# A change to a kernel

A Trainium2 kernel in raw Bass. Each change is traced through the code before it is run; then its result is given, and at the end why.

## The inputs

From the reference program:

~~~python
D_MODEL = 1024
BATCH = 1
SEQ = 512
DEPTH = 1
CHUNK = 64
EPS = 1e-6
POOL_WINDOWS = (2, 4, 8, 16)
POOL_WIDTH = D_MODEL
POOL_GROUP = POOL_WIDTH // len(POOL_WINDOWS)
LRU_WIDTH = D_MODEL
LRU_BLOCKS = 16
LRU_BLOCK = LRU_WIDTH // LRU_BLOCKS
CONV_WIDTH = 4
LRU_C = 8.0
SB_HEADS = 8
SB_HEAD_DIM = 128
SB_WIDTH = SB_HEADS * SB_HEAD_DIM
Q_BLOCK = 128
N_BRANCH = 3
IN_COLS = POOL_WIDTH + LRU_WIDTH + 3 * SB_WIDTH + N_BRANCH * D_MODEL
D_FF = ((8 * D_MODEL + 3 * 256 - 1) // (3 * 256)) * 256
DEPTH_2 = 2
HEAD_DIM = 64
MOBA_HEADS = 8
MOBA_BLOCK = 256
MOBA_TOPK = 3
MOBA_QCHUNK = 16
DIFF_HEADS = 4
DIFF_HEAD_DIM = 64
DIL_HEADS = 8
DIL_CONFIGS = ((128, 1), (512, 4), (2048, 16))
DIL_BLOCK = 128
MLA_HEADS = 4
MLA_Q_RANK = 256
MLA_KV_RANK = 128
MLA_NOPE_DIM = 128
MLA_ROPE_DIM = 64
MLA_V_DIM = 128
ROPE_THETA = 10000.0
REL_BUCKETS = 32
REL_MAX_DIST = 1024
N_BIAS_HEADS = MOBA_HEADS + DIFF_HEADS + DIL_HEADS
D_FF_2 = 2816
CONV_WIDTH_2 = 3
NEG = -1e30
def setup_inputs(seed=0):
    out = dict(first_inputs(seed))
    for name, value in second_inputs(seed + 1).items():
        if name != "x":
            out[name + "_2"] = value
    return out
def setup_inputs(seed=0):
    import zlib
    import numpy as np
    out = dict(_drawn_inputs(seed))
    spreads = {}
    factors = {'norm_mix': 3.035,
     'b_gate': 8.0,
     'b_rg': 8.0,
     'b_ig': 8.0,
     'q_norm': 8.0,
     'k_norm': 8.0,
     'norm_ffn': 3.776,
     'even_norm1_2': 4.173,
     'diff_subln_2': 5.131,
     'odd_norm1_2': 8.0,
     'mla_q_norm_2': 8.0,
     'mla_kv_norm_2': 8.0,
     'ffn_norm_2': 3.43,
     'ffn_conv_b_2': 4.972}
    for name, (base, spread) in spreads.items():
        noise = np.random.default_rng([zlib.crc32(name.encode()), seed]).standard_normal(out[name].shape)
        drawn = base * np.exp(spread * noise) if base else spread * noise
        out[name] = __import__('jax').numpy.asarray(drawn.astype(out[name].dtype))
    for name, factor in factors.items():
        out[name] = (out[name] * factor).astype(out[name].dtype)
    return out
~~~

## The kernel

This version passes the check below. Parts that the changes do not touch are left out, as marked.

~~~python
from contextlib import ExitStack
import math
import numpy as np
import concourse.bass as bass
from concourse import mybir
F32 = mybir.dt.float32
F32R = mybir.dt.float32r
ALU = mybir.AluOpType
ACT = mybir.ActivationFunctionType
AX = mybir.AxisListType
P = 128
S = 512
D = 1024
KT = D // P
NB = S // P
FF = 2816
FT = FF // P
HALF = FT // 2
EPS = 1e-6
CHUNK = KT * 2 * P
# ... lines 21 to 26 left out
PIECES = 4
# ... lines 28 to 38 left out
STAGES = [("qk", 8, 0), ("v", 4, 0), ("mix", len(MIX), 0), ("out", 4, 0), ("ffn0", FT, 0), ("down0", 16, 1),
          ("eqk", 4, 0), ("ev", 4, 0), ("mq", 4, 0), ("eout", 4, 0), ("ffn1", FT, 0), ("down1", 16, 1),
          ("oqk", 6, 0), ("ov", 2, 0), ("mla", 2, 0), ("oout", 4, 0), ("ffn2", FT, 0), ("down2", 16, 1)]
BASE, WHERE, COUNT = {}, {}, {name: count for name, count, _ in STAGES}
_n, _in = 0, [0, 0]
for _name, _count, _kind in STAGES:
    BASE[_name], WHERE[_name] = _n, _in[_kind]
    _n, _in[_kind] = _n + _count, _in[_kind] + _count
CHUNKS = _n
MAIN, DOWNS = _in
UNITS = [(kind, n, u) for kind, pairs in (("diff", 4), ("moba", 4), ("dil", 4), ("mla", 2)) for n in range(pairs)
         for u in range(2)]
# ... lines 51 to 62 stand in the diff
_at = 0
for _name, _k in [("norm_mix", 8), ("b_gate", 24), ("pool_scale", 8), ("conv_w", 32), ("conv_b", 8), ("b_rg", 8),
                  ("b_ig", 8), ("lru_lambda", 8), ("qk_norm", 16), ("norm_ffn", 8), ("even_norm", 8),
                  ("odd_norm", 8), ("mla_q_norm", 2), ("mla_kv_norm", 1), ("ffn_norm", 16), ("final", 8),
                  ("ffn_b", 2 * FT), ("ffn_w", 6 * FT), ("subln", 8), ("one_scale", 16), ("even_scale", 16),
                  ("odd_scale", 12), ("subln_factor", 8), ("edge", 64), ("eps", 1)]:
# ... lines 69 to 71 left out
def program(nc, wmain, wdown, xin, cols_in, mats_in, rg_in, rope_in, onehot_in, add_in, rel_in, lam_in, out, table):
# ... lines 73 to 98 left out
        return place(name, shape, dt, at=arena + int(tile * T))
    ah = over("act_high", [P, FT, S], 0, F32R)
    al = over("act_low", [P, FT, S], FT, F32R)
    qk = over("qk", [P, 16, S], 0)
    vt = over("v_tokens", [P, NB, D], 16)
# ... lines 104 to 132 left out
    bt = over("bias", [P, 2, S], 40)
    rope = over("rope", [P, 2, S], 42)
    mla_qk = place("mla_qk", [P, KT, S], at=mla_qk_at)
# ... lines 136 to 142 left out
    YT = {("eout", 0): 4, ("eout", 1): 0, ("oout", 0): 0, ("oout", 1): 4}
# ... lines 144 to 154 left out
    dss = small[:, 24:40].rearrange("p (q h) -> p q h", q=NB)
# ... lines 156 to 164 left out
    with ExitStack() as ctx:
        names = {}
        def sem(name):
            if name not in names:
                names[name] = ctx.enter_context(nc.semaphore(name))
            return names[name]
        bank = [ctx.enter_context(nc.psum_tensor(f"bank{b}", [P, S], F32)) for b in range(8)]
        raw_landed = [sem("raw_landed_0"), sem("raw_landed_1")]
        high_ready, low_ready = sem("high_ready"), sem("low_ready")
# ... lines 174 to 186 left out
        def repeat(eng, rounds, steps=None, per=0):
# ... lines 188 to 190 left out
            first = steps.n if steps else 0
# ... lines 192 to 198 left out
        def col(name, k, n=1):
            if type(k) is int:
                return cols[:, COLS[name] + k:COLS[name] + k + n]
            return cols[:, bass.ds(k + COLS[name], n)]
# ... lines 203 to 217 left out
        def _(sp_):
            def stream(name, count, down):
                source, width = (wdown, DOWN) if down else (wmain, CHUNK)
                n0, at = BASE[name], WHERE[name]
                def load(i, c):
                    if n0 + c >= 2:
                        sp_.wait_ge(low_ready, i * (2 * PIECES) + PIECES * (n0 + c - 1))
# ... lines 225 to 232 left out
            first, second = slice(0, CHUNK // 2), slice(CHUNK // 2, CHUNK)
            def load_x(n):
                sp_.dma_start(xT[:, 2 * n:2 * n + 2, :], xin[:, 2 * n:2 * n + 2, :]).then_inc(x_landed[n], 16)
            sp_.dma_start(raw[:, 0, first], wmain[0, :, first]).then_inc(begin_landed[0], 16)
# ... lines 237 to 242 left out
            sp_.dma_start(raw[:, 1, first], wmain[1, :, first]).then_inc(begin_landed[1], 16)
# ... lines 244 to 251 left out
            for h, tokens in enumerate(token_halves):
                for t in range(0, KT, 2):
                    sp_.wait_ge(sem("final_ready"), KT * h + t + 2)
                    sp_.dma_start(out[:, t:t + 2, tokens], qk[:, t:t + 2, tokens]).then_inc(out_stored, 16)
            sp_.wait_ge(out_stored, 16 * KT)
        @block.tensor
        def _(pe):
# ... lines 259 to 272 left out
            def piece(i, n, p):
                pe.wait_ge(low_ready, i * PIECES + (PIECES * n + p + 1))
# ... lines 275 to 336 left out
            def paired(name, chunks, x0, x1, ready, read0, read1, free_after, x0_ready=None, x1_ready=None,
# ... lines 338 to 344 left out
                n0 = BASE[name]
# ... lines 346 to 361 left out
            def down(name, x, ready, read, free_after, x_ready, n):
# ... lines 363 to 365 left out
                n0 = BASE[name]
# ... lines 367 to 410 left out
            def scores(g, b):
                kind, m, u = UNITS[g]
                n = (b + 1) * P
                q = slice(b * P, n)
                if b == 0:
                    pe.wait_ge(sem("q_staged"), g + 1)
                    if kind == "mla":
# ... lines 418 to 422 left out
                if kind == "mla":
                    if g == MLA and b == 0:
                        spare_free(pe, ("uv", 2), ("uv", 3))
                        pe.wait_ge(sem("roped"), 3)
                    pe.matmul(target, qs[:, u, q], mla_qk[:, 4 + 2 * m + u, 0:n], start=True, stop=False)
                    last = pe.matmul(target, gs[:, u, q], qk[:, 11, 0:n], start=False, stop=True)
                else:
                    k = {"moba": 4, "diff": 12, "dil": 4}[kind] + m
                    last = pe.matmul(target, qs[:, u, q], qk[:, k, 0:n], start=True, stop=True)
# ... lines 432 to 439 left out
            def values(g, b):
                kind, m, u = UNITS[g]
                pe.wait_ge(sem("pt_odd" if b % 2 else "pt_even"), 2 * g + b // 2 + 1)
                if b == 0 and g:
                    pe.wait_ge(sem("y_read"), g)
                dh, c = {"moba": (64, m * P + 64 * u), "dil": (64, m * P + 64 * u), "diff": (P, m * P + 4 * P),
                         "mla": (P, (4 + 2 * m + u) * P)}[kind]
                for k in range(b + 1):
# ... lines 448 to 457 stand in the diff
                        if g + 1 < end:
                            scores(g + 1, b)
                        if (g, b) != (first, 0):
                            fill(g, b)
                        if b:
                            values(g, b - 1)
                    values(g, NB - 1)
# ... lines 465 to 472 left out
            def moba_product(t, k):
                target = spare(("mq", t)) if k == 0 else spare_bank(("mq", t))
                if t % 2 == 0 and k % 2 == 0:
                    piece(0, BASE["mq"] + t // 2, k // 2)
# ... lines 477 to 479 left out
                    last.then_inc(sem("spare_ready"), 1)
            def out_product(name, half, t, k, target):
                n = 2 * half + t // 4
                if t % 4 == 0:
                    piece(0, BASE[name] + n, k)
# ... lines 485 to 494 left out
                    last.then_inc(sem("spare_ready"), 1)
            def rotate(n):
                if n:
                    spare_free(pe, ("uq", 3 + n))
                pe.matmul(spare(("rot", n)), small_rot, qk[:, 11 + n, :], start=True, stop=True)\
                  .then_inc(sem("spare_ready"), 1)
            def mla_query(j, k):
                if j == 4 and k == 0:
                    pe.wait_ge(sem("cl_ready"), 3)
                    chunk(0, BASE["mla"])
                last = products(spare(("uq", j)) if k == 0 else spare_bank(("uq", j)), weights(0, j, 2, 6 * P)[k:k + 1],
                                [(ch[k], cl[k])], start=k == 0, stop=k == 1)
                if k:
                    last.then_inc(sem("spare_ready"), 1)
            def mla_key(j):
                if j == 0:
                    chunk(0, BASE["mla"] + 1)
                products(spare(("uk", j)), weights(1, j, 1), [(ch[2], cl[2])]).then_inc(sem("spare_ready"), 1)
            def mla_value(b):
                tokens = slice(b * P, (b + 1) * P)
                products(spare(("uv", b)), [(ch[2][:, tokens], cl[2][:, tokens])],
                         [(wh[:, 1, 4 * P:8 * P], wl[:, 1, 4 * P:8 * P])]).then_inc(sem("spare_ready"), 1)
            def fill(g, b):
                if g < 7:
                    moba_product(g, 2 * b)
                    moba_product(g, 2 * b + 1)
                elif g < 9:
                    moba_product(7, 4 * (g - 7) + b)
                elif g == 9:
                    target = spare(("eturn", b))
                    pe.wait_ge(sem("y_token"), b + 1)
                    turn(target, 4 + b).then_inc(sem("spare_ready"), 1)
                elif g < DIL:
# ... lines 528 to 543 stand in the diff
                        pe.wait_ge(sem("y_read"), MLA)
                    turn(target, b).then_inc(sem("spare_ready"), 1)
                else:
                    t = 2 * (g - MLA - 1) + b // 2
                    first_half("oout", t, b % 2 * 2)
                    first_half("oout", t, b % 2 * 2 + 1)
            def project_out(name, ready, read, units, turned):
                first, heads = YT[name, 1], 2 if name == "eout" else 1
                pe.wait_ge(sem("s_read"), 4 * units)
                for h in range(4):
# ... lines 554 to 559 left out
                    turn(bank[TURN_BANK[h]], first + h).then_inc(sem("turned"), 1)
# ... lines 561 to 617 left out
            for i in range(2):
                for c in range(2):
                    w = [(wh[:, c, k * S:(k + 1) * S], wl[:, c, k * S:(k + 1) * S]) for k in range(KT // 2)]
                    x = acts(xh, xl, 4 * c, KT // 2)
                    for b in range(NB):
                        if c == 0 and i == 0:
                            pe.wait_ge(sem("qk_read"), 12 + b + 1)
                        elif c == 0:
                            pe.wait_ge(sem("v_read"), b + 1)
                        tokens = slice(b * P, (b + 1) * P)
                        last = products(bank[b][:, :], [(h[:, tokens], l[:, tokens]) for h, l in x], w,
                                        start=c == 0, stop=c == 1,
                                        arrive=None if b else (0, BASE["v"] + 2 * i + c, 1))
# ... lines 631 to 699 left out
            def lru_gates(t):
# ... lines 701 to 704 left out
                elif t == 1:
# ... lines 706 to 709 left out
                first = 2 + 4 * (t % 2)
                pe.matmul(bank[first][:, :], rga[:, t, :], xc[:, t % 2, :], start=True, stop=True)
                pe.matmul(bank[first + 1][:, :], rgb[:, t, :], xc[:, t % 2, :], start=True,
# ... lines 713 to 741 left out
            for t in range(KT):
                if t < 2:
                    pe.wait_ge(sem("lru_conv"), 3 * KT)
                elif t < 4:
# ... lines 746 to 749 left out
            def pool_product(n, c):
                for g in range(2):
                    f = 4 * c + 2 * g
                    piece(0, BASE["mix"] + n, g)
# ... lines 754 to 788 left out
                down(f"down{n}", acts(ah, al, 0, FT), "d_ready", "d_read", [("f_scaled", (n + 1) * (FT + 2))],
                     "f_low", n)
            ffn(0, 1)
            feature_major("eqk", 4, acts(xh, xl), "eqk_ready", "eqk_read", [], ("xl_ready", KT * 2), norm=2,
                          first=2)
# ... lines 794 to 801 stand in the diff
                          first=2)
            pe.wait_ge(sem("d_read"), 20)
            token_scales(4)
            def compressed_sums():
                for t in range(3):
                    pe.wait_ge(sem("c_square"), t + 1)
                    pe.matmul(bank[6 + t // 2][:, :], ones, tmpb[:, t % 2, :], start=t != 1,
# ... lines 809 to 817 stand in the diff
        def _(pool):
            def low(i, n, c, width=S):
                pool.wait_ge(high_ready, i + (n + 1))
                for p in range(PIECES):
                    part = slice(p * width, min((p + 1) * width, CHUNK if width == S else DOWN))
                    pool.tensor_tensor(wl[:, c, part], raw[:, c, part], wh[:, c, part].bitcast(F32),
                                       ALU.subtract).then_inc(low_ready, 1)
            def stage(name, count):
                n0 = BASE[name] + 2
                rounds = count // 2 - (1 if n0 + count > CHUNKS else 0)
                down = count // 2 - 1 if name.startswith("down") else 0
                if down:
                    for i in repeat(pool, down):
                        for c in range(2):
                            low(i * 2, n0 + c, c, 3 * P)
                if rounds > down:
                    for i in repeat(pool, rounds - down):
                        for c in range(2):
                            low(i * 2, n0 + 2 * down + c, c)
            def query(g):
                kind, n, u = UNITS[g]
# ... lines 839 to 841 left out
                if g == MOBA or kind == "moba" and u == 0:
                    spare_free(pool, ("mq", 2 * n))
                if g == MLA:
                    spare_free(pool, ("uq", 2), ("uq", 3))
                    pool.wait_ge(sem("roped"), 3)
                if kind == "mla":
                    pool.tensor_copy(gs[half, u, :], qk[half, n + 12, :]).then_inc(sem("rope_staged"), 1)
                    pool.wait_ge(sem("rope_staged"), 2 * n + u + 1)
                    pool.tensor_copy(qs[:, u, :], mla_qk[:, 2 * n + u, :]).then_inc(sem("q_staged"), 1)
                else:
                    first = {"moba": 0, "diff": 8, "dil": 0}[kind] + n
                    pool.tensor_copy(qs[half, u:u + 1, :], qk[half, first:first + 1, :]).then_inc(sem("q_staged"), 1)
# ... lines 854 to 856 left out
                row = {"moba": 2 * n + u, "diff": 8 + n, "dil": 12 + 2 * n + u, "mla": MASK_ROW}[kind]
# ... lines 858 to 861 left out
            def begin(g, lows, ready, ready_at, free, zeroed):
                pool.wait_ge(low_ready, PIECES * lows)
# ... lines 864 to 868 left out
                if g == DIL:
# ... lines 870 to 874 left out
            for c in range(2):
                for p in range(PIECES):
                    part = slice(p * S, (p + 1) * S)
                    pool.wait_ge(sem("begin_high") if p < 2 else high_ready, c + 1)
                    pool.tensor_tensor(wl[:, c, part], raw[:, c, part], wh[:, c, part].bitcast(F32), ALU.subtract)\
                        .then_inc(low_ready, 1)
            stage("qk", 8)
# ... lines 882 to 890 left out
            stage("eqk", 4)
            pool.wait_ge(table_stored, 16)
            begin(0, BASE["ev"] + 2, "eqk_read", 12, 10, 0)
            stage("ev", 4)
# ... lines 895 to 903 stand in the diff
            pool.wait_ge(sem("d_read"), 20)
            pool.dma_start(rope[:, :, :], rope_in).then_inc(sem("rope_landed"), 16)
            stage("oqk", 6)
            begin(DIL, BASE["ov"] + 2, "oqk_read", 16, 20, 2)
            stage("ov", 2)
# ... lines 909 to 917 stand in the diff
        @block.scalar
        def _(act):
            step = Steps(act, sem("act_step"))
            def refill(c, n, i=0, width=CHUNK):
# ... lines 922 to 926 left out
            def deviation(v):
                act.preload_act_table(ACT.Sqrt)
                act.wait_ge(sem("sums_ready"), v + 1)
                act.activation(tmpb[:, 1, :], bank[7][:, :], ACT.Sqrt, bias=col("eps", 0), scale=1.0 / D)\
                   .then_inc(sem("std_ready"), 1)
            def split_x(v, t, gain=None, g0=0, added=("x_ready", 0)):
                act.wait_ge(sem(added[0]), added[1] + t + 1)
                if gain:
                    act.activation(xh[:, t, :], xT[:, t, :], ACT.Copy, scale=col(gain, g0 + t))\
# ... lines 936 to 939 left out
            def refills(name, chunks, ready, per, last=False):
                n0 = BASE[name] + 2
# ... lines 942 to 945 left out
            def value_refills(name, chunks, ready):
                n0 = BASE[name] + 2
# ... lines 948 to 952 left out
            def projected_out(name, ready, read, v, gain, g0):
                for c in range(4):
                    act.wait_ge(sem(ready), 2 * c + 2)
                    refill(c % 2, BASE[name] + 2 + c)
                    split_x(v, 2 * c, gain, g0, (read, 4))
                    split_x(v, 2 * c + 1, gain, g0, (read, 4))
            def ffn(n, v, gain, g0):
                deviation(v)
                n0 = BASE[f"ffn{n}"] + 2
                act.preload_act_table(ACT.Gelu if n else ACT.Silu)
                for i in repeat(act, FT // 2):
                    for j in range(2):
# ... lines 965 to 967 left out
                        else:
                            k = (n - 1) * FT
                            act.activation(tmpa[:, j, :], gs[:, j, :], ACT.Identity,
                                           bias=col("ffn_b", i * 2 + (k + j)),
                                           scale=col("ffn_w", i * 2 + (3 * k + 2 * FT + j)))\
# ... lines 973 to 982 left out
                n0 = BASE[f"down{n}"] + 2
# ... lines 984 to 988 left out
            def last_deviations():
                act.preload_act_table(ACT.Sqrt)
                act.wait_ge(sem("square_added"), KT * 6 - 2)
                for h, tokens in enumerate(token_halves):
# ... lines 993 to 996 left out
                    act.activation(last_std[:, 2 * h:2 * h + 2], bank[3][:, 2 * h:2 * h + 2], ACT.Sqrt,
                                   bias=col("eps", 0), scale=1.0 / D).then_inc(sem("std_ready"), 1)
            def exponent(g, b):
                u, n = UNITS[g][2], (b + 1) * P
                act.wait_ge(sem("s_read"), 4 * g + b + 1)
                act.activation(tq[:, b, 0:n], tq[:, b, 0:n], ACT.Exp, bias=nm[:, u, b:b + 1], scale=-1.0,
# ... lines 1003 to 1009 left out
            def spare_refill(use, c, n, second):
                part = slice(CHUNK // 2, CHUNK) if second else slice(0, CHUNK // 2)
                if not second:
                    act.wait_ge(sem("spare_ready"), SPARE[use] + 1)
                    act.wait_ge(raw_landed[c], 16 * (n // 2 + 1))
                half = act.activation(wh[:, c, part], raw[:, c, part], ACT.Copy)
# ... lines 1016 to 1022 stand in the diff
                    for b in range(NB):
                        if b % 2 == 0:
                            copy_even(g, b)
# ... lines 1026 to 1037 stand in the diff
                elif g == 9:
                    spare_refill(("mq", 7), 1, BASE["mq"] + 5, second)
                elif g == 14:
                    spare_refill(("eout", 3), 0, BASE["eout"] + 2, second)
                elif g == 20:
                    spare_refill(("uq", 3), 0, BASE["mla"] + 2, second)
                elif g == 22:
                    spare_refill(("uv", 3), 1, BASE["mla"] + 3, second)
                elif g == 27:
                    spare_refill(("oout", 3), 0, BASE["oout"] + 2, second)
            def turn_high(name, half, t, source):
                act.activation(YS[name, half][0][t], source, ACT.Copy,
                               scale=col("subln" if name == "eout" else "one_scale", YT[name, half] + t))\
                   .then_inc(sem("turn_high"), 1)
            def mla_copy(use, target, **kw):
                act.wait_ge(sem("spare_ready"), SPARE[use] + 1)
                act.activation(target, spare_bank(use), ACT.Copy, **kw).then_inc(spare_read(use), 1)
            def spare_out(g, b):
                if g in (9, MLA):
                    name, use = ("eout", "eturn") if g == 9 else ("oout", "oturn")
                    act.wait_ge(sem("spare_ready"), SPARE[use, b] + 1)
# ... lines 1059 to 1072 stand in the diff
                    turn_high(name, 1, h, bank[TURN_BANK[h]][:, :])
                refill(1, BASE[name] + 3)
                for t in range(KT):
                    if t == 3:
                        act.wait_ge(sem(ready), 4)
                        refill(0, BASE[name] + 4)
                    split_x(v, t, gain, g0, (read, 4))
                act.wait_ge(sem(ready), KT)
                refill(1, BASE[name] + 5)
# ... lines 1082 to 1088 left out
            def split(*tiles):
                for t in tiles:
                    act.wait_ge(x_landed[t // 2], 16)
                    act.activation(xh[:, t, :], xT[:, t, :], ACT.Copy, scale=col("norm_mix", t))\
                        .then_inc(sem("xh_ready"), 1)
            def squares(*tiles):
                for t in tiles:
                    act.activation(qk[:, 8 + t, :], xT[:, t, :], ACT.Square).then_inc(sem("x_square"), 1)
# ... lines 1097 to 1114 left out
            for t in range(16):
                if t % 2 and t > 1:
                    act.wait_ge(sem("qk_ready"), t + 1)
                    refill(t // 2 % 2, BASE["qk"] + t // 2 + 2)
                if t == 8:
                    act.wait_ge(sem("lambda_sums"), 2)
                    act.activation(t1, col("lru_lambda", 0, 8), ACT.Abs).then_inc(sem("lambda_abs"), 1)
                    act.wait_ge(sem("lambda_abs"), 1)
                    act.activation(t1, t1, ACT.Exp, scale=-1.0).then_inc(sem("lambda_exp"), 1)
                    act.activation(lam2, lam2, ACT.Exp).then_inc(sem("lambda_exp"), 1)
# ... lines 1125 to 1127 left out
                act.activation(sq[:, t % 4, :], qk[:, t, :], ACT.Square).then_inc(sem("qk_square"), 1)
# ... lines 1129 to 1131 left out
            n0 = BASE["v"] + 2
            for i in range(2):
                act.wait_ge(sem("v_ready"), 5 * i + 1)
                refill(0, n0 + 2 * i)
                if i == 0:
                    act.wait_ge(sem("qk_var"), 1)
                    act.activation(gs[0:16, 0, :], gs[0:16, 0, :], ACT.Sqrt).then_inc(sem("qk_std"), 1)
                for b in range(NB):
                    act.wait_ge(sem("v_ready"), 5 * i + b + 2)
                    act.wait_ge(sem("token_copied"), 1)
                    act.activation(vt[:, b, i * S:(i + 1) * S], bank[b][:, :], ACT.Copy, scale=token_rstd[:, b:b + 1])\
# ... lines 1143 to 1145 left out
            def mix_refill(n):
                act.wait_ge(sem("tile"), DONE[n])
                refill(n % 2, BASE["mix"] + n + 2)
            def softplus(h):
# ... lines 1150 to 1154 left out
                for j, (w, z) in enumerate(tiles):
                    act.wait_ge(sem("sp_chain"), at + j + 1)
                    act.activation(w, w, ACT.Exp, scale=-1.0).then_inc(sem("sp_chain"), 1)
                for j, (w, z) in enumerate(tiles):
                    act.wait_ge(sem("sp_chain"), at + j + 4)
                    act.activation(w, w, ACT.Ln, bias=1.0).then_inc(sem("ln_ready"), 1)
            def sb_weights(h):
                for j, w in enumerate((S, S, 2 * P)):
                    act.wait_ge(sem("z_done"), 3 * h + j + 1)
                    act.activation(wz[:, j, 0:w], bank[3 * (h % 2) + j][:, 0:w], ACT.Exp).then_inc(sem("w_ready"), 1)
            def sb_output(h):
                act.wait_ge(sem("sy_ready"), h + 1)
                act.activation(qk[:, h, :], bank[6][:, :], ACT.Copy).then_inc(sem("sy_read"), 1)
            act.preload_act_table_set("natural_log_exp_and_others")
# ... lines 1169 to 1185 left out
            for t in range(KT):
                act.activation(yh[:, t, :], qk[:, t, :], ACT.Copy).then_inc(sem("yh0_ready"), 1)
            def lru_base(t):
# ... lines 1189 to 1191 left out
                act.activation(xc[:, t % 2, :], bank[t % 2][:, :], ACT.Identity, bias=col("conv_b", t),
                               scale=col("conv_w", 24 + t)).then_inc(sem("lru_base"), 1)
            def lru_sigmoids(t):
# ... lines 1195 to 1197 left out
                first = 2 + 4 * (t % 2)
                act.activation(rr[:, t % 2, :], bank[first][:, :], ACT.Sigmoid, bias=col("b_rg", t))                   .then_inc(sem("lru_sigmoid"), 1)
                act.activation(ii[:, t % 2, :], bank[first + 1][:, :], ACT.Sigmoid, bias=col("b_ig", t))                   .then_inc(sem("lru_sigmoid"), 1)
            for m in range(4):
# ... lines 1202 to 1212 left out
                for t in pair:
                    act.wait_ge(sem("lru_sigmoid"), 2 * t + 2)
                    act.activation(tanh[:, t % 2, :], rr[:, t % 2, :], ACT.Tanh, scale=decay8[:, t:t + 1])                       .then_inc(sem("lru_tanh"), 1)
                for t in pair:
                    act.wait_ge(sem("lru_tanh"), t + 1)
                    act.activation(rr[:, t % 2, :], rr[:, t % 2, :], ACT.Exp, scale=ndecay8[:, t:t + 1])                       .then_inc(sem("lru_a"), 1)
                mix_refill(MIX.index(("g2y", m)))
                for t in pair:
                    act.wait_ge(sem("lru_m2"), 2 * t + 2)
                    act.activation(tanh[:, t % 2, :], tanh[:, t % 2, :], ACT.Sqrt).then_inc(sem("lru_mult"), 1)
# ... lines 1223 to 1238 left out
            for n, (kind, m) in enumerate(MIX):
# ... lines 1240 to 1250 left out
                if kind[2:] == "x":
# ... lines 1252 to 1254 left out
                    for j in range(2):
                        act.wait_ge(sem("tile"), TILE[kind, 2 * m + j])
                        act.activation((gs if m % 2 else tmpa)[:, j, :], bank[4 + j][:, :], ACT.Sigmoid,
                                       bias=col("b_gate", 8 * b + 2 * m + j)).then_inc(sem("gate_ready"), 1)
# ... lines 1259 to 1276 left out
            for t in range(3):
                if t == 2:
                    act.wait_ge(sem("c_sum"), 1)
                act.activation(tmpb[:, t % 2, :], qk[:, 8 + t, :], ACT.Square).then_inc(sem("c_square"), 1)
            for t in range(2):
                act.wait_ge(sem("c_var"), t + 1)
                act.activation(tmpa[:, t, :], tmpa[:, t, :], ACT.Sqrt).then_inc(sem("c_std"), 1)
            for t in range(3):
                act.wait_ge(sem("c_normed"), t + 1)
                act.activation(ch[t], qk[:, 8 + t, :], ACT.Copy).then_inc(sem("ch_ready"), 1)
# ... lines 1287 to 1292 left out
        def _(dve):
            step = Steps(dve, sem("dve_step"))
            def inverse(v):
                dve.wait_ge(sem("std_ready"), v + 1)
                dve.reciprocal(rstd[:, :], tmpb[:, 1, :]).then_inc(sem("rstd_ready"), 1)
                dve.wait_ge(sem("rstd_ready"), v + 1)
            def norm_last():
# ... lines 1300 to 1307 left out
                def invert(h):
                    pair = slice(2 * h, 2 * h + 2)
                    dve.wait_ge(sem("std_ready"), 7 + h)
                    dve.reciprocal(last_rstd[:, pair], last_std[:, pair]).then_inc(sem("rstd_ready"), 1)
# ... lines 1312 to 1339 left out
            def scaled_values(name, chunks, ready, read):
                for i in repeat(dve, chunks // 2):
                    for b in range(NB):
                        dve.wait_ge(sem(ready), i * 5 + (b + 2))
                        dve.tensor_scalar(vt[:, b, cut(i * S, S)], bank[b][:, :], token_rstd[:, b:b + 1], None,
                                          ALU.mult).then_inc(sem(read), 1)
            def residual(ready, read, v, gain=None, g0=0, n=None, banks=(0, 1, 2, 3) * 2):
                banks = banks if n is None else (0, 1) * 4
                for t in range(KT if n != 2 else KT - 1):
# ... lines 1349 to 1352 left out
                    if n is not None:
# ... lines 1354 to 1356 left out
                        dve.tensor_tensor(xT[:, t, :], xT[:, t, :], gs[:, t % 2, :], ALU.add)\
                           .then_inc(sem("x_ready"), 1)
                    else:
                        dve.tensor_tensor(xT[:, t, :], xT[:, t, :], bank[banks[t]][:, :], ALU.add)\
                           .then_inc(sem(read), 1)
                    if gain:
                        dve.wait_ge(sem("xh_ready"), KT * v + t + 1)
                        dve.scalar_tensor_tensor(xl[:, t, :], xT[:, t, :], col(gain, g0 + t),
# ... lines 1365 to 1367 left out
                    if t:
                        dve.wait_ge(sem("square_added"), KT * (v - 1) + t)
                        dve.tensor_tensor(tmpb[:, 0, :], tmpb[:, 0, :], tmpa[:, t % 2, :], ALU.add)\
# ... lines 1371 to 1377 left out
            def ffn(n, v, gain, g0):
                inverse(v)
                for i in repeat(dve, FT // 2, step, 2 if n else 0):
# ... lines 1381 to 1384 left out
                    if n:
                        for j in range(2):
# ... lines 1387 to 1389 left out
                            step(dve.scalar_tensor_tensor(a[:, 1:S], gs[:, j, 0:S - 1],
                                                          col("ffn_w", i * 2 + (k + FT + j)), a[:, 1:S],
                                                          ALU.mult, ALU.add))
                            dve.scalar_tensor_tensor(a[:, 2:S], gs[:, j, 0:S - 2], col("ffn_w", i * 2 + (k + j)),
                                                     a[:, 2:S], ALU.mult, ALU.add).then_inc(sem("f_conv"), 1)
# ... lines 1395 to 1405 left out
            def shifted(g, b):
                u, n = UNITS[g][2], (b + 1) * P
# ... lines 1408 to 1413 left out
                dve.tensor_tensor_reduce(tq[:, b, 0:n], scores, bt[:, u, 0:n][:, ::-1], -1.0,
                                         3.0e38, ALU.add, ALU.min, nm[:, u, b:b + 1])\
# ... lines 1416 to 1423 left out
            def normalised(g):
                kind, n, u = UNITS[g]
                dve.wait_ge(sem("pv_done"), 4 * g + 4)
                step(dve.reciprocal(rd[:, u, :], rs[:, u, :]))
                if kind != "diff":
                    dh, c = (P, (4 + 2 * n + u) * P) if kind == "mla" else (64, n * P + 64 * u)
# ... lines 1430 to 1433 left out
                if u:
                    step(dve.tensor_scalar(rd[:, 1, :], rd[:, 1, :], nlam, None, ALU.mult))
                dve.tensor_tensor(blocks((tmpa, tmpb)[u][:, 0, :]), blocks(bank[6][:, :]),
                                  rd[:, u, :].unsqueeze(2).to_broadcast([P, NB, P]), ALU.mult)\
                   .then_inc(sem("y_read"), 1)
                if u:
                    dve.wait_ge(sem("y_read"), g + 1)
# ... lines 1441 to 1451 stand in the diff
            def attend(first, end):
                for b in range(NB):
                    shifted(first, b)
                for g in range(first, end):
                    for b in range(NB):
                        if b % 2:
                            copy_odd(g, b)
                        if g + 1 < end:
                            shifted(g + 1, b)
                        if MOBA + 1 <= 4 * (g - MOBA) + b + MOBA <= MOBA + 4:
# ... lines 1462 to 1469 stand in the diff
                dve.scalar_tensor_tensor(qk[:, target, :], spare_bank(("mq", t)), col("even_scale", target), rstd[:, :],
                                         ALU.mult, ALU.mult).then_inc(spare_read(("mq", t)), 1)
            def turn_low(name, half, t, source, high, read):
                dve.wait_ge(sem("turn_high"), high)
                h, l = YS[name, half]
                dve.scalar_tensor_tensor(l[t], source, col("subln" if name == "eout" else "one_scale", YT[name, half] + t),
                                         h[t].bitcast(F32), ALU.mult, ALU.subtract).then_inc(read, 1)
            def half_added(name, t):
                dve.wait_ge(sem("spare_ready"), SPARE[name, t] + 1)
                dve.tensor_tensor(xT[:, t, :], xT[:, t, :], spare_bank((name, t)), ALU.add)\
                   .then_inc(spare_read((name, t)), 1)
            def rotated(n):
                x, use = qk[:, 11 + n, :], SPARE["rot", n]
                if n == 0:
                    dve.wait_ge(sem("rope_landed"), 16)
                dve.wait_ge(sem("spare_ready"), use + 1)
                dve.tensor_tensor(tmpb[:, 0, :], spare_bank(("rot", n)), rope[:, 1, :], ALU.mult)\
                   .then_inc(spare_read(("rot", n)), 1)
                spare_free(dve, ("rot", n))
                step(dve.tensor_tensor(x, x, rope[:, 0, :], ALU.mult))
                dve.tensor_tensor(x, x, tmpb[:, 0, :], ALU.add).then_inc(sem("roped"), 1)
                dve.wait_ge(sem("roped"), n + 1)
            def spare_out(g, b):
# ... lines 1493 to 1495 left out
                elif g == 8:
                    if b == 3:
                        moba_copy(7)
                elif g == 9:
                    turn_low("eout", 0, b, spare_bank(("eturn", b)), b + 1, spare_read(("eturn", b)))
                elif 10 <= g < DIL:
                    if b == 3:
# ... lines 1503 to 1510 stand in the diff
                    half_added("oout", 2 * (g - MLA - 1) + b // 2)
            def project_out(name, ready, read, v, gain, g0, high):
                for h in range(4):
                    turn_low(name, 1, h, bank[TURN_BANK[h]][:, :], high + h + 1, sem("turn_read"))
# ... lines 1515 to 1517 left out
            for t in range(KT):
                dve.wait_ge(sem("xh_ready"), t + 1)
                dve.scalar_tensor_tensor(xl[:, t, :], xT[:, t, :], col("norm_mix", t), xh[:, t, :].bitcast(F32),
                                         ALU.mult, ALU.subtract).then_inc(sem("xl_ready"), 1)
            for t in range(1, KT):
                dve.wait_ge(sem("x_square"), t + 1)
                step(dve.tensor_tensor(tmpb[:, 0, :], tmpb[:, 0, :] if t > 1 else qk[:, 8, :], qk[:, 8 + t, :], ALU.add))
            dve.sem_inc(sem("squares_ready"), 1)
            inverse(0)
            def lambdas():
                dve.wait_ge(inputs_landed, 4 * 16)
                for k in range(2):
                    step(dve.tensor_tensor(tmpa[:, 0, 0:64], lamb[:, 2 * k, :], lamb[:, 2 * k + 1, :], ALU.mult))
                    dve.tensor_reduce(lam2[:, k:k + 1], tmpa[:, 0, 0:64], AX.X, ALU.add).then_inc(sem("lambda_sums"), 1)
                    dve.wait_ge(sem("lambda_sums"), k + 1)
                step(dve.tensor_scalar(col("qk_norm", 0, 8), col("qk_norm", 0, 8), 128 ** -0.5, None, ALU.mult))
                step(dve.tensor_tensor(col("subln", 0, 8), col("subln", 0, 8), col("subln_factor", 0, 8), ALU.mult))
            def decays():
                lam_col = col("lru_lambda", 0, 8)
                dve.wait_ge(sem("lambda_exp"), 2)
                step(dve.tensor_scalar(t2, t1, 2.0, None, ALU.add))
                step(dve.reciprocal(t2, t2))
                step(dve.tensor_tensor(t1, t1, t2, ALU.mult))
                step(dve.tensor_tensor(t2, t1, t1, ALU.mult))
                step(dve.tensor_scalar(t3, t2, 1.0 / 15, None, ALU.mult))
                for k in (13, 11, 9, 7, 5, 3):
                    step(dve.scalar_tensor_tensor(t3, t3, 1.0 / k, t2, ALU.add, ALU.mult))
                step(dve.scalar_tensor_tensor(t3, t3, 1.0, t1, ALU.add, ALU.mult))
                step(dve.tensor_scalar(t4, lam_col, -1.0, 0.0, ALU.mult, ALU.max))
                step(dve.scalar_tensor_tensor(t3, t3, 2.0, t4, ALU.mult, ALU.add))
                step(dve.tensor_scalar(decay8, t3, 8.0, None, ALU.mult))
                step(dve.tensor_scalar(ndecay8, t3, -8.0, None, ALU.mult))
                step(dve.tensor_tensor(nlam, lam2[:, 1:2], lam2[:, 0:1], ALU.subtract))
                step(dve.tensor_scalar(nlam, nlam, -LAM_INIT, None, ALU.add))
            for t in range(17):
# ... lines 1553 to 1556 left out
                if t < 16:
                    dve.wait_ge(sem("qk_ready"), t + 1)
                    dve.tensor_tensor(qk[:, t, :], bank[QK_BANK[t % 6]][:, :], rstd[:, :], ALU.mult)\
# ... lines 1560 to 1573 left out
            for j in range(2):
                c = slice(j * TW // 2, (j + 1) * TW // 2)
                dve.tensor_tensor(tt[:, c], bank[5 + j][0:ROWS, 0:TW // 2], ad[:, c], ALU.add)\
# ... lines 1577 to 1581 left out
            dve.tensor_scalar(r, bank[4][0:16, :], 1.0 / P, EPS, ALU.mult, ALU.add).then_inc(sem("qk_var"), 1)
            dve.wait_ge(sem("qk_std"), 1)
            step(dve.reciprocal(r, r))
            step(dve.tensor_copy(qkrstd[:, 0, :], r))
            dve.tensor_tensor(qkrstd[:, 1, :], r, qkrstd[:, 0, :].bitcast(F32), ALU.subtract)\
               .then_inc(sem("qk_rstd"), 1)
            def qk_norm(n):
                t = n // 2 + 8 * (n % 2)
                dve.wait_ge(sem("qk_spread"), n + 1)
                dve.scalar_tensor_tensor(qk[:, t, :], qk[:, t, :], col("qk_norm", t), bank[4 + n % 4][:, :], ALU.mult,
                                         ALU.mult).then_inc(sem("qk_normed"), 1)
            def x_normed(t):
# ... lines 1594 to 1599 left out
                dve.scalar_tensor_tensor(tmpa[:, t % 2, :], xT[:, t, :], col("norm_mix", t), rstd[:, :], ALU.mult,
# ... lines 1601 to 1607 left out
            def softplus(h):
                c = h % 2
                for j, w in enumerate((S, S, 2 * P)):
                    dve.wait_ge(sem("ln_ready"), 3 * h + j + 1)
                    last = dve.scalar_tensor_tensor(sp[:, c, j, 0:w], bank[3 * c + j][:, 0:w], 0.0,
                                                    sp[:, c, j, 0:w], ALU.max, ALU.add)
# ... lines 1614 to 1621 left out
                for x, high, low in zip(*parts):
                    dve.tensor_tensor(low, x, high.bitcast(F32), ALU.subtract).then_inc(sem("sp_ready"), 1)
# ... lines 1624 to 1641 left out
            def lru_convolution(t):
                x = xc[:, t % 2, :]
                dve.wait_ge(sem("lru_base"), t + 1)
                for k in (1, 2, 3):
                    dve.scalar_tensor_tensor(x[:, k:S], bank[t % 2][:, 0:S - k], col("conv_w", 8 * (3 - k) + t),
                                             x[:, k:S], ALU.mult, ALU.add).then_inc(sem("lru_conv"), 1)
# ... lines 1648 to 1782 left out
def _constants():
    p = np.arange(P)
    upper = (p[None, :] > p[:, None]).astype(np.float32)
    rot = np.zeros((P, P), np.float32)
# ... lines 1787 to 1800 left out
    add = np.stack([causal] * 12 + [dilated] * 8 + [causal]).astype(np.float32)
# ... lines 1802 to 1805 left out
def _layout(x, norm_mix, w_in, b_gate, w_pool, pool_scale, conv_w, conv_b, w_rg, b_rg, w_ig, b_ig, lru_lambda,
# ... lines 1807 to 1814 left out
    uq = mla_w_uq_2[0].reshape(2 * P, 4, 192)
    uq = np.concatenate([uq[:, :, :P].reshape(2 * P, -1), uq[:, :, P:].reshape(2 * P, -1)], axis=1)
# ... lines 1817 to 1834 left out
    mats, rope, onehot, add, edge = _constants()
# ... lines 1836 to 1872 left out
~~~

## The check

Each version is built for the chip and then run in the instruction-level simulator with its race detector on. The run must end, and the outputs must be finite and agree with the reference within bounds. A version can fail by a data race, a semaphore race, a deadlock, NaN or inf, wrong values, a read of memory that it has not written, or a refusal by the build. The simulator fills memory that was never written with NaN and refuses most reads of bytes that still belong to an earlier tile. The race detector takes semaphore waits and drains, with what follows from them, as order. Queue order serves between TensorE's matmuls and transposes, except in the row-tile case below; on another engine it does not order a compute instruction's write after an earlier compute instruction's read, whatever the distance. It also counts as data races, when nothing orders them, two engines on one PSUM bank and 32-partition quadrant, reads included; two matmuls from different row tiles of one tiling mode into one bank and quadrant; and two Pool instructions in which different Q7 cores both read or both write the same 16 partitions, the cores being counted from each operand's start partition. A wait on an engine's compute instruction covers its earlier compute instructions. Most reads of SBUF or PSUM bytes last written under another tensor's name are refused, padding included.

## Change 1, to the kernel above

~~~diff
--- before.py
+++ after.py
@@ -51,12 +51,15 @@
 MOBA, DIL, MLA = 8, 16, 24
 SPARE = {}
 for _use in ([("mq", t) for t in range(8)] + [("eturn", t) for t in range(4)] + [("eout", t) for t in range(6)]
-             + [("rot", 0), ("uq", 4), ("uq", 5), ("rot", 1), ("rot", 2)] + [("uq", j) for j in range(4)]
+             + [("rot", 0), ("uq", 4), ("uq", 5), ("uq", 0), ("rot", 1), ("uq", 1), ("rot", 2), ("uq", 2), ("uq", 3)]
              + [("uk", j) for j in range(4)] + [("uv", b) for b in range(4)]
              + [("oturn", t) for t in range(4)] + [("oout", t) for t in range(6)]):
     SPARE[_use] = len(SPARE)
 SPARE_BANK = {use: (7, 2)[n % 2] for use, n in SPARE.items()}
 SCORES = ((0, 0), (1, 0), (0, P), (3, 0))
+SLOTS = [("rot", 0)] + [("uq", 4)] * 2 + [("uq", 5)] * 2 + [("uq", 0)] * 2 + [("rot", 1)] + [("uq", 1)] * 2
+SLOTS += [("rot", 2)] + [("uq", 2)] * 2 + [("uq", 3)] * 2 + [("uk", j) for j in range(4)]
+SLOTS += [("uv", b) for b in range(4)] + [(None, 0)] * 9
 TURN_BANK = (3, 0, 1, 6)
 OUT_BANK = (7, 2, 3, 0, 1, 6, 4, 5)
 COLS = {}
@@ -448,10 +451,13 @@
                     last = pe.matmul(bank[6][:, b * dh:(b + 1) * dh], pts[:, b % 2, k * P:(k + 1) * P],
                                      vt[:, k, c:c + dh], start=k == 0, stop=k == b)
                 last.then_inc(sem("pv_done"), 1)
-            def attend(first, end):
+            def attend(first, end, values_read):
                 for b in range(NB):
+                    if b < 2 or b == 3:
+                        pe.wait_ge(sem(values_read[0]), values_read[1] + b + 1)
                     scores(first, b)
-                fill(first, 0)
+                    if b == 1:
+                        fill(first, 0)
                 for g in range(first, end):
                     for b in range(NB):
                         transposes(g, b)
@@ -528,16 +534,15 @@
                     first_half("eout", g - 10, b)
                 elif g < MLA:
                     at = 4 * (g - DIL) + b
-                    if at in (0, 5, 6):
-                        rotate((0, 5, 6).index(at))
-                    elif at < 5:
-                        mla_query(4 + (at - 1) // 2, (at - 1) % 2)
-                    elif at < 15:
-                        mla_query((at - 7) // 2, (at - 7) % 2)
-                    elif at < 19:
-                        mla_key(at - 15)
-                    elif at < 23:
-                        mla_value(at - 19)
+                    kind, n = SLOTS[at]
+                    if kind == "rot":
+                        rotate(n)
+                    elif kind == "uq":
+                        mla_query(n, int(SLOTS[at - 1] == ("uq", n)))
+                    elif kind == "uk":
+                        mla_key(n)
+                    elif kind == "uv":
+                        mla_value(n)
                 elif g == MLA:
                     target = spare(("oturn", b))
                     if b == 0:
@@ -794,8 +799,7 @@
             pe.wait_ge(sem("d_read"), 10)
             token_scales(2)
             token_major("ev", 4, acts(xh, xl), "ev_ready", "ev_read", [("eqk_read", 12), ("token_copied", 2)])
-            pe.wait_ge(sem("ev_read"), 12)
-            attend(0, DIL)
+            attend(0, DIL, ("ev_read", 8))
             project_out("eout", "eo_ready", "eo_read", DIL, 0)
             ffn(1, 3)
             feature_major("oqk", 6, acts(xh, xl), "oqk_ready", "oqk_read", [], ("xl_ready", KT * 4), norm=4,
@@ -809,9 +813,8 @@
                               stop=t != 0).then_inc(sem("c_sum"), 1)
             token_major("ov", 2, acts(xh, xl), "ov_ready", "ov_read", [("oqk_read", 16), ("token_copied", 3)],
                         compressed_sums)
-            pe.wait_ge(sem("ov_read"), 8)
             pe.wait_ge(sem("c_var"), 2)
-            attend(DIL, len(UNITS))
+            attend(DIL, len(UNITS), ("ov_read", 4))
             project_out("oout", "oo_ready", "oo_read", len(UNITS), 4)
             ffn(2, 5)
         @block.gpsimd
@@ -895,9 +898,10 @@
             pool.wait_ge(low_ready, PIECES * (BASE["ev"] + 6))
             for g in range(2, DIL):
                 query(g)
-                if g in (4, 6, 8, 10):
-                    low(0, BASE["mq"] + g // 2, g // 2 % 2)
-                    pool.wait_ge(low_ready, PIECES * (BASE["mq"] + g // 2 + 1))
+                if g in (4, 6, 8, 12):
+                    n = min(g // 2, 5)
+                    low(0, BASE["mq"] + n, n % 2)
+                    pool.wait_ge(low_ready, PIECES * (BASE["mq"] + n + 1))
             stage("eout", 4)
             stage("ffn1", FT)
             stage("down1", 16)
@@ -909,9 +913,10 @@
             pool.wait_ge(low_ready, PIECES * (BASE["ov"] + 4))
             for g in range(DIL + 2, len(UNITS)):
                 query(g)
-                if g in (22, 24):
-                    low(0, BASE["mla"] + g // 2 - 9, g // 2 % 2 ^ 1)
-                    pool.wait_ge(low_ready, PIECES * (BASE["mla"] + g // 2 - 8))
+                if g in (23, 25):
+                    n = (g - 19) // 2
+                    low(0, BASE["mla"] + n, n % 2)
+                    pool.wait_ge(low_ready, PIECES * (BASE["mla"] + n + 1))
             stage("oout", 4)
             stage("ffn2", FT)
             stage("down2", 16)
@@ -1016,7 +1021,7 @@
                 if second:
                     half.then_inc(high_ready, 1)
             def attend(first, end):
-                act.preload_act_table(ACT.Exp)
+                act.preload_act_table_set("natural_log_exp_and_others")
                 for b in range(NB):
                     exponent(first, b)
                 for g in range(first, end):
@@ -1026,12 +1031,15 @@
                         if g + 1 < end:
                             exponent(g + 1, b)
                         spare_out(g, b)
+                        if (g, b) == (MOBA, 0):
+                            diff_scales()
                         if b % 2:
                             refilled(g, b == 3)
-                    if g == MOBA - 1:
-                        act.wait_ge(sem("diff_var"), 1)
-                        act.activation(dss, dss, ACT.Sqrt).then_inc(sem("diff_std"), 1)
-                        act.preload_act_table(ACT.Exp)
+            def diff_scales():
+                act.wait_ge(sem("diff_squares"), 4)
+                act.activation(dss, dss, ACT.Ln, bias=col("eps", 0), scale=1.0 / P).then_inc(sem("diff_scale"), 1)
+                act.wait_ge(sem("diff_scale"), 1)
+                act.activation(dss, dss, ACT.Exp, scale=-0.5).then_inc(sem("diff_scale"), 1)
             def refilled(g, second):
                 if g in (2, 4, 6):
                     spare_refill(("mq", g - 1), g // 2 % 2 ^ 1, BASE["mq"] + 1 + g // 2, second)
@@ -1059,14 +1067,13 @@
                     turn_high(name, 0, b, spare_bank((use, b)))
                 elif DIL <= g < MLA:
                     at = 4 * (g - DIL) + b
-                    if at in (2, 4):
-                        mla_copy(("uq", 3 + at // 2), qk[:, 11 + at // 2, :], scale=192 ** -0.5)
-                    elif at in (8, 10, 12, 14):
-                        mla_copy(("uq", at // 2 - 4), mla_qk[:, at // 2 - 4, :], scale=192 ** -0.5)
-                    elif 15 <= at < 19:
-                        mla_copy(("uk", at - 15), mla_qk[:, at - 11, :])
-                    elif 19 <= at < 23:
-                        mla_copy(("uv", at - 19), vt[:, at - 19, S:2 * S])
+                    kind, n = SLOTS[at]
+                    if kind == "uq" and SLOTS[at - 1] == ("uq", n):
+                        mla_copy(("uq", n), qk[:, 8 + n, :] if n >= 4 else mla_qk[:, n, :], scale=192 ** -0.5)
+                    elif kind == "uk":
+                        mla_copy(("uk", n), mla_qk[:, 4 + n, :])
+                    elif kind == "uv":
+                        mla_copy(("uv", n), vt[:, n, S:2 * S])
             def project_out(name, ready, read, v, gain, g0, turned):
                 for h in range(4):
                     act.wait_ge(sem("turned"), turned + h + 1)
@@ -1441,11 +1448,9 @@
                     y, w = yt[:, :, (4 + n) * P:(5 + n) * P], blocks(tmpa[:, 1, :])
                     step(dve.tensor_tensor(y, blocks(tmpa[:, 0, :]), blocks(tmpb[:, 0, :]), ALU.add))
                     step(dve.tensor_tensor(w, y, y, ALU.mult))
-                    step(dve.tensor_reduce(dss[:, :, n:n + 1], w, AX.X, ALU.add))
+                    dve.tensor_reduce(dss[:, :, n:n + 1], w, AX.X, ALU.add).then_inc(sem("diff_squares"), 1)
             def diff_normed(h):
-                if h == 0:
-                    dve.wait_ge(sem("diff_std"), 1)
-                    step(dve.reciprocal(dss, dss))
+                dve.wait_ge(sem("diff_scale"), 2)
                 y = yt[:, :, (4 + h) * P:(5 + h) * P]
                 dve.tensor_tensor(y, y, dss[:, :, h:h + 1].to_broadcast([P, NB, P]), ALU.mult)\
                    .then_inc(sem("y_token"), 1)
@@ -1462,8 +1467,6 @@
                             diff_normed(4 * (g - MOBA) + b - 1)
                         spare_out(g, b)
                     normalised(g)
-                    if g == MOBA - 1:
-                        dve.tensor_scalar(dss, dss, 1.0 / P, EPS, ALU.mult, ALU.add).then_inc(sem("diff_var"), 1)
             def moba_copy(t):
                 target = t // 2 + 4 * (t % 2)
                 dve.wait_ge(sem("spare_ready"), SPARE["mq", t] + 1)
@@ -1503,8 +1506,9 @@
                         half_added("eout", g - 10)
                 elif DIL <= g < MLA:
                     at = 4 * (g - DIL) + b
-                    if at in (0, 5, 6):
-                        rotated((0, 5, 6).index(at))
+                    kind, n = SLOTS[at]
+                    if kind == "rot":
+                        rotated(n)
                 elif g == MLA:
                     turn_low("oout", 0, b, spare_bank(("oturn", b)), 8 + b + 1, spare_read(("oturn", b)))
                 elif g > MLA and b % 2:
~~~

### Trace

1. Hunks in order.
 - `SPARE`: `uq 0` moves ahead of `rot 1` and `rot 2`, and `uq 1` ahead of `rot 2`; banks still alternate 7, 2. A new `SLOTS` list is added.
 - PE `attend` takes `values_read`, waits in steps, and issues `fill(first, 0)` after `scores(first, 1)`.
 - PE `fill`, ACT `spare_out` and DVE `spare_out` read `SLOTS`.
 - The full waits `ev_read` 12 and `ov_read` 8 go.
 - Pool lows: eout chunk 1 after query 12; the oout chunks after queries 23 and 25.
 - ACT: one table set for attention; `diff_scales` (Ln, Exp) replaces the square root.
 - DVE: `dss` reduces increment `diff_squares`; the variance and reciprocal operations go.

2. `SLOTS` length: 1 + 2 + 2 + 2 + 1 + 2 = 10, then 1 + 2 + 2 + 4 = 19, then 4 + 9 = 32. `at = 4 * (g - DIL) + b` runs 0 to 31, so no index runs off. The slots are rot0 at 0, uq4 at 1-2, uq5 at 3-4, uq0 at 5-6, rot1 at 7, uq1 at 8-9, rot2 at 10, uq2 at 11-12, uq3 at 13-14, uk at 15-18, uv at 19-22. For `k`, slot 1 sees rot0 before it and gives 0; slot 2 sees uq4 and gives 1; slot 8 sees rot1 and gives 0. Each query gets k = 0, then k = 1.

3. Do the `SPARE` numbers follow issue order? rot0 18, uq4 19, uq5 20, uq0 21, rot1 22, uq1 23, rot2 24, uq2 25, uq3 26, uk from 27: the same order as the slots. Thus `spare_ready` reaches `SPARE[use] + 1` exactly at that use. Bank 7 gets 18, 20, 22, 24, 26; bank 2 gets 19, 21, 23, 25. The helper `spare` is left out. Each bank's previous use is read at an earlier slot: uq0 at slot 5 follows uq4, copied at slot 2; rot1 at 7 follows uq5, copied at 4; uq3 at 13 follows rot2, read at 10. No circular wait appears.

4. Does rot1 read `qk[:, 12]` after its copy? ACT writes `qk[:, 8 + n, :]`, that is 12 for uq4 and 13 for uq5. PE waits `spare_free(pe, ("uq", 3 + n))`, which names uq4 and uq5. DVE then rewrites the tile after `spare_ready` for the rotation, so it follows PE's read. `tmpb[:, 0]` is reused by `rotated(1)` after `roped` 1 was waited. Closed.

5. `mla_qk[:, 0]` is now written at slot 6 instead of slot 8, and tile 1 at 9 instead of 10. Its address `mla_qk_at` is in left-out lines, so an older tenant cannot be named. Pool reads it for units 24 on, after `spare_free(pool, ("uq", 2), ("uq", 3))`. Uses 25 and 26 are the last of both banks among the queries, so uq0 (21) and uq1 (23) are behind them.

6. The stepped waits: what values does `ev_read` take? DVE increments 4 per round, 2 rounds for ev and 1 for ov, 8 and 4 in all, while the old waits were 12 and 8. The four extra are in left-out lines. The same surplus of 4 shows in `oqk_read` 16 for 12 tiles and `eqk_read` 12 for 8, and a surplus of 2 in `d_read` 10 for 8 tiles over two banks, which fits one opening credit per bank. The last round's bank b is then read at 8 + b + 1 (ev) and 4 + b + 1 (ov), exactly the new waits.

7. Which banks do the early instructions touch? `SCORES` gives bank 0 for b = 0, bank 1 for b = 1, bank 0 from column 128 for b = 2, bank 3 for b = 3. The waits cover bank 0 (9), bank 1 (10), and everything (12) before b = 3. `fill(first, 0)` uses mq0 (index 0) or rot0 (index 18), both even, so bank 7, not bank 2, which DVE may still be reading. Bank 2 is first touched by a later fill, after the wait for 12. For `DIL`, bank 7 held `c_sum`'s third tile; `pe.wait_ge(sem("c_var"), 2)` still stands before `attend`. Within `attend`, `vt` is read only in `values`, also after 12. No bank conflict.

8. Can the moved fill stall PE in a cycle? `moba_product(0, 0)` waits for lows of mq chunk 0, made in Pool's `stage("ev", 4)` from ACT refills that depend on `ev_ready`, not on later scores. `rotate(0)` reads `qk[:, 11]`, already covered by `oqk_read` 16. No cycle.

9. Pool lows. For g = 4, 6, 8, 12, n is 2, 3, 4, 5 with halves 0, 1, 0, 1; ACT refills these at g = 2, 4, 6, 9 into halves 0, 1, 0, 1. PE needs chunk 5 (eout 1) first at `t = 4`, g = 14, where `scores(15)` needs query 15 in any case, beyond query 12. SP's load of mq+6 waits for lows through mq+4, done after query 8, so ACT's refill at g = 14 is fed. For g = 23, 25, n is 2, 3 with halves 0, 1, matching ACT at g = 20 and 22. PE needs oout 0 at g = 25 and oout 1 at g = 27. Low 2 comes before query 24 and low 3 before query 26, so both precede queries PE needs anyway. ACT's refill at g = 27 needs raw half 0, released by low 2. No deadlock.

10. The unstepped reduce: it reads `tmpa[:, 1]` and the next pair rewrites that tile on DVE. Queue order does not order a DVE write after an earlier read. But the next `normalised` begins `step(dve.reciprocal(rd[:, u, :], rs[:, u, :]))`; assuming, as every use implies, that `step` waits on its own instruction, that wait covers the reduce. It runs before tile 0 or tile 1 of `tmpa` is written again. Closed.

11. `diff_scales`: the four increments come from g = 1, 3, 5, 7, so `diff_squares` 4 means all columns of `dss` are written. ACT computes Ln(dss / 128 + eps) in place, waits `diff_scale` 1, then Exp(-0.5 ·), an inverse square root of the same quantity as before. The eps column is already a bias in `deviation`. The Trainium skill, on ScalarE activation LUTs, says one set, `natural_log_exp_and_others`, has both exp and ln, and Copy is filler in every set; the name is already used in this kernel. So no function is missing from the active set.

12. Is there a cycle around (8, 0)? ACT reaches `diff_scales` after `exponent(9, 0)`, which needs DVE's `shifted(9, 0)`; DVE issues that after `normalised(7)` and before its first `diff_normed` at (8, 1). The four normalisations run at (8, 1), (8, 2), (8, 3), (9, 0), each behind `diff_scale` 2, reached only when the Exp is complete. PE's turns at g = 9 wait on `y_token`. The removed `diff_var` and `diff_std` waits have no printed user left.

13. Weighed: no fault follows from the printed lines. The riskiest new access is the early scores matmul into bank 0 while DVE still empties banks 1 to 3; `values_read[1] + b + 1` per bank closes it, together with bank 7 for the moved fill. What remains open is the unseen address of `mla_qk` under the two earlier query tiles. The forecast is a pass.

Verdict before the run: it passes the check (chance of passing: 82 in 100).

### Result

The version passed the check. It also gave the right result on a Trainium2 chip.

## Why change 1 passed

A near version failed with a data race:

~~~text
RaceCondition: Single-core race (core 0)
READ(qk_r_98) without proper synchronization with prior op WRITE(qk_64) which is Activation instruction #744, but this READ is only synchronized with Activation instructions through #742.
Prior Instruction I-10333 : ACT Activation wait:S[spare_ready]>=21 out=[dt.float32@qk_64_set+7168:[[8192, 128], [1, 512]]] in=[dt.float32@bank7_set:[[512, 128], [1, 512]], 0, 0.07216878364870322, 0] func=ActivationFunctionType.Copy  update:S[spare_read_0]++1
[cut]
~~~

From that version to this one:

~~~diff
--- before.py
+++ after.py
@@ -1070,5 +1070,5 @@
                     kind, n = SLOTS[at]
                     if kind == "uq" and SLOTS[at - 1] == ("uq", n):
-                        mla_copy(("uq", n), qk[:, 8 + n + 1, :] if n >= 4 else mla_qk[:, n, :], scale=192 ** -0.5)
+                        mla_copy(("uq", n), qk[:, 8 + n, :] if n >= 4 else mla_qk[:, n, :], scale=192 ** -0.5)
                     elif kind == "uk":
                         mla_copy(("uk", n), mla_qk[:, 4 + n, :])
~~~

The near version breaks the copy's destination. The old code put the two rope queries at `11 + at // 2` with `at` 2 and 4, tiles 12 and 13. With `SLOTS` the index comes from `n`, and `qk[:, 8 + n, :]` gives the same 12 and 13 for `n` 4 and 5. These are the tiles that `rotate(1)` and `rotate(2)` read as `qk[:, 11 + n, :]`, behind `spare_free(pe, ("uq", 3 + n))`.

The near version has `8 + n + 1`. Its message shows a write at element 7168 of an 8192-element row. 7168 / 512 is tile 14, from bank 7 after `spare_ready` 21. `SPARE` gives `("uq", 5)` number 20, so this is its copy, one tile too far.

The reading instruction is cut. It may be a matmul of `mla_query(0, 0)` or `mla_query(0, 1)`, if one of their compressed operands lies in tile 14: number 21 uses bank 2, last used by `("uq", 4)`, so neither has to wait for the later copy, which would fit a reader not synchronized with #744. The placement of `ch` and `cl` is left out.

The deciding rule is in the message: a read of written bytes needs synchronization with that write. Ordering each tile's consumers behind its own copy works only if the copy lands in that tile.

The trace in hindsight. The forecast was right. Step 4 decided it: tiles 12 and 13, and `spare_free` naming uq4 and uq5, recount correctly, as does bank order in step 3. Step 4 tested only the rotation's readers, not what else lives in neighbouring `qk` tiles, which the near version exposes.

Step 6 rests on a guess about opening credits, step 10 on an assumption about `step`, and steps 3 and 5 on the left-out `spare` and `mla_qk_at`. The pass settles, for this version, that no race, deadlock or wrong value arises from the earlier `mla_qk` writes, the per-bank waits or the unstepped reduce. Step 11's Ln and Exp scale also gave the right result on the chip.

To carry over. When a slot table replaces index arithmetic, evaluate the old and new destination for every entry, and check that each result lands in the tile its guarded consumers read and not in a neighbour whose readers wait for something else.
